# A change to a kernel

A Trainium2 kernel in Tile. Each change is traced through the code before it is run; then its result is given, and at the end why.

## The inputs

From the reference program:

~~~python
D_MODEL = 1024
BATCH = 1
SEQ = 512
DEPTH = 2
A_GROUPS = 8
A_GROUP_DIM = 64
A_WIDTH = A_GROUPS * A_GROUP_DIM
A_CHUNK = 128
B_HEADS = 8
B_HEAD_DIM = 64
B_WIDTH = B_HEADS * B_HEAD_DIM
B_BRANCHES = ((128, 1), (512, 4), (2048, 16))
B_BLOCK = 128
C_HEADS = 4
C_DK = 128
C_DV = 256
C_GATE_RANK = 16
C_TAU = 16.0
C_CHUNK = 64
D_FF = 2816
CONV_W = 3
EPS = 1e-6
NEG = -1e30
N_EVEN = (DEPTH + 1) // 2
N_ODD = DEPTH // 2
EVEN_IN = 2 * A_WIDTH + 3 * B_WIDTH
ODD_IN = 2 * C_HEADS * C_DK + 2 * C_HEADS * C_DV + C_GATE_RANK
N_HEADS_ATTN = 8
HEAD_DIM = 64
N_KV_GROUPS = 2
HEADS_PER_GROUP = N_HEADS_ATTN // N_KV_GROUPS
D_ATTN = N_HEADS_ATTN * HEAD_DIM
D_KV = N_KV_GROUPS * HEAD_DIM
D_CONV = D_MODEL - D_ATTN
CONV_WIDTH = 3
CMP_BLOCK = 32
CMP_STRIDE = 16
CMP_OVERLAP = CMP_BLOCK // CMP_STRIDE
CMP_HIDDEN = 256
SEL_BLOCK = 64
SEL_RATIO = SEL_BLOCK // CMP_STRIDE
N_SELECT = 16
WINDOW = 512
Q_BLOCK = 128
ROPE_THETA = 500000.0
ROPE_DIM = HEAD_DIM // 4
NEG_INF = -1e30
def setup_inputs(seed=0):
    out = dict(first_inputs(seed))
    for name, value in second_inputs(seed + 1).items():
        if name != "x":
            out[name + "_2"] = value
    return out
def setup_inputs(seed=0):
    import zlib
    import numpy as np
    out = dict(_drawn_inputs(seed))
    spreads = {}
    factors = {'ev_a_ln_b': 8.0,
     'ev_q_g': 5.195,
     'ev_k_g': 4.489,
     'ffn_conv_b': 4.357,
     'cmp_pe_k_2': 8.0,
     'cmp_pe_v_2': 2.941,
     'ffn2_norm_post_2': 2.714}
    for name, (base, spread) in spreads.items():
        noise = np.random.default_rng([zlib.crc32(name.encode()), seed]).standard_normal(out[name].shape)
        drawn = base * np.exp(spread * noise) if base else spread * noise
        out[name] = __import__('jax').numpy.asarray(drawn.astype(out[name].dtype))
    for name, factor in factors.items():
        out[name] = (out[name] * factor).astype(out[name].dtype)
    return out
~~~

## The kernel

This version passes the check below. Parts that the changes do not touch are left out, as marked.

~~~python
from contextlib import ExitStack
import heapq
import math
from itertools import chain
import concourse.bass as bass
import concourse.tile as tile
from concourse import mybir
F32 = mybir.dt.float32
F32R = mybir.dt.float32r
I32 = mybir.dt.int32
AF = mybir.ActivationFunctionType
ALU = mybir.AluOpType
AX = mybir.AxisListType
S = 512
D = 1024
NT = 4
# ... lines 17 to 22 left out
HALF = [slice(0, 512), slice(512, 1024)]
def tok(t):
    return slice(t * 128, t * 128 + 128)
class Core:
    def __init__(self, ctx, tc):
        self.tc, self.nc = tc, tc.nc
        pool = lambda name, **k: ctx.enter_context(tc.tile_pool(name=name, **k))
        self.const = pool("const", bufs=1)
# ... lines 31 to 37 stand in the diff
        self.mhalf = self.const.tile([128, 1], F32, name="mhalf")
        self.nc.vector.memset(self.mhalf, -0.5)
        self.x = [self.res.tile([128, D], F32, name=f"x{t}") for t in range(NT)]
        self.ready, self.raws = [], []
        self.clk, self.seq, self.queue, self.inside = 0.0, 0, [], False
    def after(self, us, fn, tag=None):
        self.seq += 1
        heapq.heappush(self.queue, (self.clk + us, self.seq, tag, fn))
    def pop(self):
        fn = heapq.heappop(self.queue)[3]
        was, self.inside = self.inside, True
        fn()
        self.inside = was
    def tick(self):
        while not self.inside and self.queue and self.queue[0][0] <= self.clk:
            self.pop()
    def ensure(self, tag):
        while any(e[2] == tag for e in self.queue):
            self.pop()
    def flush(self):
        while self.queue:
            self.pop()
    def mm(self, out, a, b, start, stop, us=None, loose=False):
        r = self.nc.tensor.matmul(out, a, b, start=start, stop=stop, skip_group_check=loose)
        n = 1
        for d in b.shape[1:]:
            n *= d
        self.clk += us if us is not None else max(n, 128) * 0.42e-3
        self.tick()
        return r
    def tr(self, out, src):
        self.clk += 0.109
        self.nc.tensor.transpose(out, src, self.ident)
        self.tick()
    def mm3(self, out, a, b, start, stop):
        self.mm(out, a[0], b[0], start, False)
        self.mm(out, a[0], b[1], False, False)
        return self.mm(out, a[1], b[0], False, stop)
    def bank(self, shape=(128, 512)):
        return self.psum.tile(list(shape), F32, name="ps")
# ... lines 78 to 84 stand in the diff
        raw = self.wraw.tile(list(shape), F32, name="raw")
        self.nc.sync.dma_start(raw, ap)
        return raw
    def split_to(self, hi, lo, src):
        r = self.nc.scalar.copy(hi, src)
        self.nc.vector.tensor_sub(lo, src, hi.bitcast(F32))
        return r.ins
    def piece(self, src):
        hi = self.wsp.tile(list(src.shape), F32R, name="wh")
        lo = self.wsp.tile(list(src.shape), F32R, name="wl")
        self.split_to(hi, lo, src)
        return hi, lo
    def rstd(self, ss, n, w, k=1.0):
        nc = self.nc
        r = self.tiny.tile([128, w], F32, name="rstd")
        nc.vector.tensor_scalar(r, ss, 1.0 / (n * k * k), EPS / (k * k), op0=ALU.mult, op1=ALU.add)
        nc.gpsimd.tensor_tensor(r, r, self.mhalf.to_broadcast([128, w]), op=ALU.pow)
        return r
    def new_xt(self):
        self.xh = self.big([128, KB, S], F32R, "xth")
        self.xl = self.big([128, KB, S], F32R, "xtl")
    def put_x(self, t, b, ps):
        dst = (slice(None), slice(4 * b, 4 * b + 4), tok(t))
        self.put = self.split_to(self.xh[dst], self.xl[dst], ps)
    def inv(self, ss, eps):
        nc = self.nc
        m = self.tiny.tile([128, 1], F32, name="rstd")
        nc.gpsimd.tensor_scalar(m, ss[:, 0:1], ss[:, 1:2], eps, op0=ALU.add, op1=ALU.add)
        nc.gpsimd.tensor_tensor(m, m, self.mhalf, op=ALU.pow)
        return m
    def norm_in(self, t, g, wait, put, acc=None):
        nc = self.nc
        x = self.x[t]
        acc = acc or [self.bank() for _ in range(2)]
        xp = self.tmp.tile([128, D], F32, name="xn")
        ss = self.tiny.tile([128, 2], F32, name="ss2")
        for b in range(2):
            nc.scalar.activation(acc[b], x[:, HALF[b]], AF.Square, scale=1.0 / 32, accum_out=ss[:, b:b + 1])
        nc.gpsimd.tensor_mul(xp[:, HALF[1]], x[:, HALF[1]], g[:, HALF[1]])
        r = self.inv(ss, EPS)
        nc.vector.scalar_tensor_tensor(xp[:, HALF[0]], x[:, HALF[0]], r, g[:, HALF[0]], op0=ALU.mult, op1=ALU.mult)
        nc.scalar.activation(xp[:, HALF[1]], xp[:, HALF[1]], AF.Copy, scale=r)
        def pe():
            for b in range(2):
                ps = self.bank((128, 4, 128))
                for j in range(4):
                    self.tr(ps[:, j], xp[:, tok(4 * b + j)])
                put(t, b, ps)
        self.after(wait, pe, ("xt", t))
    def new_forms(self):
# ... lines 135 to 137 left out
        for n in ("11", "12", "22", "s1", "s2", "s3", "s4"):
            f = self.mid([128, 2, 4, 256], F32R, "f" + n)
            self.forms[n] = f[:, 0], f[:, 1]
        self.forms["21"] = self.forms["s4"]
    def put_forms(self, t, b, ps):
        nc = self.nc
        c = tok(t // 2)
        q = [self.raw4[:, j, :, c] for j in range(4)]
        def form(n, src):
            self.split_to(self.forms[n][0][:, :, c], self.forms[n][1][:, :, c], src)
        if t % 2 == 0:
            form(("11", "12")[b], ps)
            nc.scalar.copy(q[b], ps)
        elif b == 0:
            self.a21 = ps
            form("21", ps)
            nc.scalar.copy(q[2], ps)
# ... lines 155 to 172 left out
        hs, ws, raw = [], [], None
# ... lines 174 to 222 left out
        raw = self.load(w[:, c0:c0 + n].rearrange("(k p) c -> p k c", p=128), (128, KB, n))
        w2 = [self.piece(raw[:, 4 * q:4 * q + 4]) for q in range(2)]
        ps = self.bank()
# ... lines 226 to 230 left out
        raw = self.load(w[:, 0:256].rearrange("(k p) c -> p k c", p=128), (128, KB, 256))
# ... lines 232 to 238 left out
        raw = self.load(w[:, p * 256:p * 256 + 256].rearrange("(k p) c -> p k c", p=128), (128, KB, 256))
# ... lines 240 to 250 left out
    def ffn(self, wg, wu, wd, finish, conv=None, late=4):
# ... lines 252 to 269 left out
        live = {}
# ... lines 271 to 284 left out
        def middle(m):
# ... lines 286 to 290 left out
            nc.scalar.copy(s.q[0][1], half(s.a, 0))
            prod(s.a, 0, "s3", s.w[7], False)
            nc.scalar.copy(s.q[1][0], half(s.a, 0))
# ... lines 294 to 297 left out
        def last(m):
            _, n, p = todo[m]
            s = live.pop(m)
# ... lines 301 to 304 left out
            else:
                gate(p)
        def gate(p):
            g = gr[:, p % 4]
            if conv is None:
                nc.scalar.activation(g, g, AF.Silu)
            else:
                c = self.tmp.tile([128, 2, S], F32, name="xn")
                for j in range(2):
                    f = 2 * p + j
                    nc.scalar.activation(c[:, j], g[:, j], AF.Identity, bias=cw[:, 3, f:f + 1], scale=cw[:, 2, f:f + 1])
                    for e in (1, 2):
                        nc.vector.scalar_tensor_tensor(c[:, j, e:], g[:, j, :S - e], cw[:, 2 - e, f:f + 1], c[:, j, e:],
                                                       op0=ALU.mult, op1=ALU.add)
                nc.scalar.activation(g, c, AF.Silu)
        self.need_x(0, 2)
        ws = [self.ready.pop() if self.ready else self.plain_weights(wg), self.plain_weights(wu)]
        ps = [[self.bank() for _ in range(2)] for _ in range(2)]
# ... lines 323 to 330 left out
        for n in range(2):
            for j in range(2):
                src = ps[n][j].rearrange("p (e a c) -> p a e c", e=2, a=2)
                dst, g = [d.rearrange("p (a e c) -> p a e c", a=2, e=2) for d in (hp(0)[:, j], gr[:, 0, j])]
                if n:
                    nc.vector.tensor_mul(dst, src, g)
                else:
                    nc.scalar.copy(g, src)
            if not n:
                gate(0)
        while self.sums:
            self.sums.pop(0)()
        for m in range(len(todo)):
            first(m)
            if m:
                last(m - 1)
            middle(m)
        last(len(todo) - 1)
        jit = [self.mid([128, 2, 2, S], F32R, "jit") for _ in range(2)]
        def part(f):
            q = jit[f // 2 % 2][:, f % 2]
            self.split_to(q[:, 0], q[:, 1], h3[f // 8][:, f % 8])
            return q[:, 0], q[:, 1]
        self.outproj(wd, FB, part, late, finish)
    def stack_q(self, q2, t, pt):
        nc = self.nc
        for e in range(2):
            src = pt[e * 64:e * 64 + 64]
            nc.scalar.copy(q2[0:64, e::2, tok(t)], src)
            nc.vector.tensor_sub(q2[64:128, e::2, tok(t)], src, q2[0:64, e::2, tok(t)].bitcast(F32))
# ... lines 361 to 405 stand in the diff
        def turn():
            if s1:
                s2.append(s1.pop(0)())
            if len(s2) > 1 or not s1:
                s2.pop(0)()
            if fill is not None:
                fill(share)
        for m, u in enumerate(units):
            if u.before is not None:
                u.before()
            s1.append(scores(m, u))
            if len(s1) >= depth:
                turn()
            elif lead:
                fill(lead)
        while s1 or s2:
            turn()
def gained(k, hi, lo, src, g):
    k.nc.scalar.activation(hi, src, AF.Copy, scale=g)
    k.nc.vector.scalar_tensor_tensor(lo, src, g, hi.bitcast(F32), op0=ALU.mult, op1=ALU.subtract)
class Finish:
# ... lines 427 to 434 left out
    def __call__(self, t, acc):
        k, nc = self.k, self.k.nc
        x = k.x[t]
        if self.mix is not None:
            yc, rs = self.mix
            for b in range(2):
                nc.vector.scalar_tensor_tensor(acc[b], acc[b], rs[:, t:t + 1], yc[:, t, HALF[b]],
                                               op0=ALU.mult, op1=ALU.add)
# ... lines 443 to 445 left out
        else:
            post = self.buf[:, 0]
            sq = k.tmp.tile([128, D], F32, name="xn")
            ss = k.tiny.tile([128, 2], F32, name="ss2")
            for b in range(2):
                nc.scalar.activation(sq[:, HALF[b]], acc[b], AF.Square, scale=1 / (32 * self.scale),
                                     accum_out=ss[:, b:b + 1])
            nc.vector.tensor_mul(acc[0], acc[0], post[:, HALF[0]])
            r = k.inv(ss, EPS / self.scale ** 2)
            nc.vector.tensor_mul(acc[1], acc[1], post[:, HALF[1]])
            for b in range(2):
                nc.vector.scalar_tensor_tensor(x[:, HALF[b]], acc[b], r, x[:, HALF[b]], op0=ALU.mult, op1=ALU.add)
                if self.out is not None:
                    nc.sync.dma_start(self.out[tok(t), HALF[b]], x[:, HALF[b]])
# ... lines 460 to 465 left out
class Bank:
    def __init__(self, tile):
        self.tile, self.last = tile, None
class Unit:
    def __init__(self, **k):
        self.gate = self.done = self.before = None
        self.start = self.stop = True
        self.__dict__.update(k)
def go(gen):
    for _ in gen:
        pass
def even_mixer(k, p, late, finish):
    nc, tc = k.nc, k.tc
    cst = k.mid([128, 1928], F32, "cst")
    cut = {}
    at = 0
    for n, w in (("ln_g", 512), ("ln_b", 512), ("q_g", 64), ("k_g", 64)):
        cut[n] = cst[:, at:at + w]
# ... lines 484 to 486 left out
        cut[n] = cst[:, at:at + w]
# ... lines 488 to 493 left out
    def ev_v(t, ps):
# ... lines 495 to 501 left out
        nc.vector.tensor_scalar(g, g, mv[:, 0:1], r, op0=ALU.subtract, op1=ALU.mult)
        nc.vector.tensor_mul(g, g, lg)
        nc.vector.tensor_add(g, g, lb)
        k.split_to(vnh[:, t], vnl[:, t], g)
# ... lines 506 to 509 left out
    def chunk(f):
        ps = k.bank((128, 2, 4, 64))
        for e in range(2):
            g = 2 * f + e
            c = slice(g * 64, g * 64 + 64)
# ... lines 515 to 518 left out
    q2 = k.big([128, 8, S], F32R, "q2")
    kn = k.mid([128, NT, 8, 64], F32, "kn")
    def qk_norm(ps, g, dst):
# ... lines 522 to 524 left out
        ss = k.tiny.tile([128, 8], F32, name="ss8")
        nc.vector.reduce_sum(ss, sq.rearrange("p (h c) -> p h c", h=8), axis=AX.X)
        r = k.rstd(ss, 64, 8)
        nc.vector.tensor_mul(dst, p3, r.unsqueeze(2).to_broadcast([128, 8, 64]))
        nc.vector.tensor_mul(dst, dst, g.unsqueeze(1).to_broadcast([128, 8, 64]))
    def ev_q(t, ps):
        qn = k.tmp.tile([128, 8, 64], F32, name="xn")
        qk_norm(ps, gq, qn)
        def pe():
            pt = k.bank((128, 4, 128))
            for j in range(4):
                k.tr(pt[:, j], qn[:, 2 * j:2 * j + 2])
            k.stack_q(q2, t, pt)
# ... lines 538 to 540 left out
    kk = k.mid([128, 2, 2, S], F32R, "kk")
    def keys(h):
        kd = k.tmp.tile([128, NT, 2, 64], F32, name="xn")
        nc.gpsimd.tensor_copy(kd, kn[:, :, h].unsqueeze(2).to_broadcast([128, NT, 2, 64]))
        def pe():
            pk = k.bank()
            for t in range(NT):
                k.tr(pk[:, tok(t)], kd[:, t])
            k.split_to(kk[:, h % 2, 0], kk[:, h % 2, 1], pk)
# ... lines 550 to 552 left out
    vh, vl = vhl[:, 0], vhl[:, 1]
    go(k.proj_tok(p["w_in"], 2048, 512, lambda t, ps: k.split_to(vh[:, t], vl[:, t], ps)))
    k.flush()
    oT = k.mid([128, NT, 512], F32, "oT")
    ug = k.mid([128, NT, 512], F32, "ug")
    sr = k.mid([128, 4, S], F32, "sr")
    pr = k.mid([128, 4, S], F32R, "pr")
    units, kf = [], {}
    for h in range(8):
        po = Bank(None)
        def out(po=po):
            if po.tile is None:
                po.tile = k.bank()
            return po
        def done(po=po, h=h):
# ... lines 568 to 574 stand in the diff
            if i == 0 and h < 7:
                u.before = lambda h=h: kf.update({h + 1: keys(h + 1)})
            if i == 2 and h < 7:
                u.before = lambda h=h: kf[h + 1]()
            units.append(u)
    rest = k.proj_tok(p["w_in"], 0, 512, lambda t, ps: nc.scalar.copy(ug[:, t], ps), tok_outer=True)
    owed = [0.0]
    def fill(us):
        owed[0] += us
        while owed[0] > 0:
            at = k.clk
            if next(rest, 0) is not None:
                break
            owed[0] -= k.clk - at
    k.attend(units, mask8, [sr[:, j] for j in range(4)], [(pr[:, 2 * j], pr[:, 2 * j + 1]) for j in range(2)],
             nc.vector, fill=fill, share=0.45, lead=1.0, depth=4)
    go(rest)
    k.flush()
    for t in range(NT):
        with tc.issue_after(k.exp):
            nc.scalar.activation(ug[:, t], ug[:, t], AF.Gelu)
        nc.vector.tensor_mul(mx[:, t], mx[:, t], ug[:, t])
    ha = k.big([128, 8, S], F32R, "ha")
    for f in range(4):
        pt = k.bank()
        for t in range(NT):
            k.tr(pt[:, tok(t)], mx[:, t, tok(f)])
        k.split_to(ha[:, f], ha[:, 4 + f], pt)
    hs = k.big([128, 8, S], F32R, "hs")
    def part(f):
# ... lines 605 to 607 left out
        k.split_to(hh, hl, oT[:, f - 4])
        return hh, hl
    k.outproj(p["w_out"], 8, part, late, finish, order=[4, 5, 0, 1, 2, 3, 6, 7])
def gla_mixer(k, p, late, finish):
# ... lines 612 to 616 left out
    sm = k.small(4 + 48)
# ... lines 618 to 620 left out
    def ev_v(t, ps, c):
        nc.scalar.copy(v[:, t, c:c + 512], ps)
    go(k.proj_tok(p["w_in"], 1024, 512, lambda t, ps: ev_v(t, ps, 0), tok_outer=True))
    b = k.mid([128, 4, S], F32, "b")
    la = k.mid([128, 4, S], F32, "la")
    ga = k.tmp.tile([16, S], F32, name="xn")
    def ev_ga(ps):
        nc.scalar.copy(ga, ps[:16])
        k.after(2, log_a, "ga")
    def log_a():
        pre = []
        for h in range(4):
            ps = k.bank()
            k.mm(ps, wa[:, tok(h)], ga, True, True, us=0.86)
# ... lines 635 to 639 left out
        for h in range(4):
            for t in range(NT):
                nc.vector.tensor_tensor_scan(b[:, h, tok(t)], k.ones.to_broadcast([128, 128]), la[:, h, tok(t)], 0.0,
                                             op0=ALU.mult, op1=ALU.add)
# ... lines 644 to 649 left out
    def exps(h):
# ... lines 651 to 653 left out
        mid, end = bh[:, :, 63], bh[:, :, 127]
# ... lines 655 to 675 left out
    vh, qs = vq[:, 0:1024], (vq[:, 1024:1536], vq[:, 1536:2048])
    kb = k.mid([128, 2048], F32R, "kp")
    kp, vl = kb[:, 0:1024].rearrange("p (e c) -> p e c", e=2), kb[:, 1024:2048]
# ... lines 679 to 686 left out
    def cols(z, h, n):
        return z[0][:, n * h:n * h + n], z[1][:, n * h:n * h + n]
    def scores(t):
        ps = k.bank((128, 4, 128))
# ... lines 691 to 721 left out
    def outs(t):
        for g in range(2):
# ... lines 724 to 730 left out
            ss = k.tiny.tile([128, 2], F32, name="ss2")
# ... lines 732 to 742 left out
    half_done, whole, oT = set(), [], []
    def stage(t):
# ... lines 745 to 750 left out
        else:
            oT.extend([k.mid([128, 4, S], F32R, "o" + n) for n in "hhll"])
            while whole:
                k.after(1, whole.pop(0), "turn")
# ... lines 755 to 758 left out
    def ev_r(t, ps, c):
# ... lines 760 to 767 left out
        if c:
            if oT:
                k.after(2, lambda: turn(t), "turn")
            else:
                whole.append(lambda: turn(t))
    def turn(t):
        for g in range(2):
            ps = k.bank((128, 4, 128))
            for j in range(4):
                k.tr(ps[:, j], r[g][:, t, tok(j)])
            k.split_to(oT[g][:, :, tok(t)], oT[2 + g][:, :, tok(t)], ps)
# ... lines 779 to 784 left out
    k.outproj(p["w_out"], 8, lambda f: (oT[f // 4][:, f % 4], oT[2 + f // 4][:, f % 4]), late, finish)
NCMP = 31
def rope_tables(k, pos, inv_freq):
    nc = k.nc
    c16 = k.const.tile([128, NT, 16], F32, name="c16")
    s16 = k.const.tile([128, NT, 16], F32, name="s16")
    pi = k.tmp.tile([128, NT], I32, name="xn")
    nc.sync.dma_start(pi, pos.rearrange("o (t p) -> p (o t)", p=128))
    wk = k.mid([128, 128], F32, "wk")
# ... lines 794 to 799 left out
    nc.vector.tensor_scalar(q, ang, 1.0 / (2 * math.pi), None, op0=ALU.mult)
# ... lines 801 to 803 left out
    for bits in (5, 13, 21, None):
        c = rest if bits is None else math.floor(rest * 2.0 ** bits) / 2.0 ** bits
        rest -= c
        nc.vector.scalar_tensor_tensor(r, q, -c, part, op0=ALU.mult, op1=ALU.add)
        part = r
    lim = 3.1415925
    nc.vector.tensor_scalar(r, r, -lim, lim, op0=ALU.max, op1=ALU.min)
    nc.scalar.activation(s16[:, :, 8:16], r, AF.Sin)
    nc.vector.tensor_scalar(s16[:, :, 0:8], s16[:, :, 8:16], -1.0, None, op0=ALU.mult)
    nc.scalar.activation(r, r, AF.Abs)
    nc.vector.tensor_scalar(r, r, -1.0, math.pi / 2, op0=ALU.mult, op1=ALU.add)
# ... lines 815 to 821 stand in the diff
    c16, s16 = cs
    cst = k.mid([128, 2048], F32, "cst")
    at = [0]
    def cell(*sh):
        n = math.prod(sh)
        c = cst[:, at[0]:at[0] + n]
        at[0] += n
        if len(sh) > 1:
            names = "abcd"[:len(sh)]
            c = c.rearrange(f"p ({' '.join(names)}) -> p {' '.join(names)}", **dict(zip(names, sh)))
        return c
    small = {}
    for n, sh in (("pe", (2, 16)), ("cw", (3, 4)), ("gn", (8,)), ("cm", (NT, NCMP)), ("rv", (1,)), ("causal", (640,))):
        small[n] = cell(*sh)
        nc.sync.dma_start(small[n], p[n])
    causal = small["causal"]
    w2k, w2v = cell(2, 2, 64), cell(2, 64)
# ... lines 839 to 853 stand in the diff
    kds = [z.rearrange("p (g e c) -> p g e c", g=2, e=2) for z in ring]
    scs = [z.rearrange("p (h n) -> p h n", h=8) for z in ring]
    count = [0]
    def rope(x, t, nh):
        a, b = ra[:, :nh], rb[:, :nh]
        g = nc.gpsimd
        bc = lambda z, c0, c1: z[:, t, c0:c1].unsqueeze(1).to_broadcast([128, nh, c1 - c0])
        g.tensor_mul(a, x[:, :, 0:16], bc(c16, 0, 16))
# ... lines 862 to 864 left out
    def keys(t, src, kind):
        kd = kds[count[0] % 4]
        count[0] += 1
        nc.scalar.copy(kd, src.rearrange("p (g c) -> p g c", g=2).unsqueeze(2).to_broadcast([128, 2, 2, 64]))
        rope(kd.rearrange("p g e c -> p (g e) c"), t, 4)
        def pe():
            ps = k.bank((128, 4, 128))
            for g in range(2):
                k.tr(ps[:, g], kd[:, g])
            k.split_to(kk[0][:, 2 * kind:2 * kind + 2, tok(t)], kk[1][:, 2 * kind:2 * kind + 2, tok(t)],
                       ps[:, :2])
        k.after(3, pe, ("kk", t))
    def ev_b(t, ps):
        cd = k.tmp.tile([128, 4, 2, 64], F32, name="xn")
        nc.scalar.copy(cd, ps[:, 0:256].rearrange("p (g c) -> p g c", g=4).unsqueeze(2).to_broadcast([128, 4, 2, 64]))
        def pe():
            pk = k.bank((128, 4, 128))
            for c in range(4):
                k.tr(pk[:, c], cd[:, c])
            c0 = t * 128
            nc.scalar.copy(k2[0:64, :, c0:c0 + 128], pk[0:64])
            e = 1 if t == 0 else 0
# ... lines 887 to 893 stand in the diff
        f = k.tmp.tile([128, 16, 2, NCMP], F32, name="xn")
        for g in range(2):
            for u in range(2):
                src = k2[:, 2 * kind + g, 16 * u:496 + 16 * u].rearrange("p (n l e) -> p l n e", n=NCMP, l=8)
                nc.vector.tensor_add(f[:, 8 * u:8 * u + 8, g], src[:, :, :, 0],
                                     small["pe"][:, kind, 8 * u:8 * u + 8].unsqueeze(2).to_broadcast([128, 8, NCMP]))
        dst = k.mid([128, 16, 2, 2 * NCMP], F32R, "flat")
        k.split_to(dst[:, :, 0], dst[:, :, 1], f.rearrange("p l g n -> p l (g n)"))
        flat[kind] = dst
    def flats2():
        k.ensure("k2")
        flats(0)
        flats(1)
# ... lines 907 to 913 stand in the diff
    go(k.proj_tok(w_in, 1024, 280, ev_c, tok_outer=True))
    def ev_a(t, ps):
        rq = k.tmp.tile([128, 8, 64], F32, name="xn")
        nc.scalar.copy(rq, ps.rearrange("p (h c) -> p h c", h=8))
        def raw():
            pt = k.bank((128, 4, 128))
            for j in range(4):
                k.tr(pt[:, j], rq[:, 2 * j:2 * j + 2])
            nc.scalar.copy(qr[:, :, tok(t)], pt)
            rope(rq, t, 8)
            k.after(3, turned, ("q", t))
        def turned():
            pt = k.bank((128, 4, 128))
            for j in range(4):
                k.tr(pt[:, j], rq[:, 2 * j:2 * j + 2])
            k.stack_q(q2, t, pt)
        k.after(1, raw, ("q", t))
    nc.gpsimd.memset(kc, 0.0)
    def hidden(kind, w1):
        ps = k.bank()
        for q in range(2):
            raw = k.load(w1[q * 1024:q * 1024 + 1024].rearrange("(l p) c -> p l c", p=128), (128, 8, 256))
            for r in range(4):
                w = k.piece(raw[:, 2 * r:2 * r + 2])
                for l in range(2):
                    m = 8 * q + 2 * r + l
                    f = flat[kind][:, m].rearrange("p e c -> p (e c)")
                    k.mm(ps[:124, :256], f, w[0][:, l], m == 0, False)
                    k.mm(ps[:124, :256], f, w[1][:, l], False, m == 15)
                    yield
        h = k.tmp.tile([124, 256], F32, name="xn")
        nc.scalar.copy(h, ps[:124, :256])
        k.after(6, lambda: turned_h(kind, h), "pc")
    def turned_h(kind, h):
        hk = (hk0, hk1)[kind]
        ps = k.bank((128, 2, 2, 62))
        for c in range(2):
            k.clk += 0.21
            nc.tensor.transpose(ps[:, c].rearrange("p e n -> p (e n)"), h[:, tok(c)], k.ident[:124, :124])
        nc.scalar.copy(hk, ps[:, :, 0])
# ... lines 954 to 956 left out
        v.tensor_scalar(hu, hu, 0.044715, 1.0, op0=ALU.mult, op1=ALU.add)
# ... lines 958 to 961 left out
        if kind == 0:
# ... lines 963 to 969 left out
        k.after(14, comp_k if kind == 0 else lambda: comp_v(hv), "pc")
    def comp_k():
        ps = k.bank((128, 2, NCMP))
        for c in range(2):
            k.mm(ps, w2k[:, c], hk0[:, c], c == 0, c == 1, us=0.21)
        nc.vector.tensor_copy(kc[0:64, :, 0:NCMP], ps[0:64])
        nc.scalar.copy(kc[64:128, :, NCMP:62], ps[64:128])
        for t in range(NT):
            k.after(3 + 4 * t, lambda t=t: comp_scores(t), "pc")
    def comp_v(hv):
        for g in range(2):
# ... lines 981 to 987 stand in the diff
        for j in range(4):
            k.mm(ps[:, j, 0:62], qr[:, j, tok(t)], kc[:, j // 2], True, True, us=0.21)
        sc = scs[t]
        nc.gpsimd.memset(sc[:, :, NCMP:32], 0.0)
        s4 = sc.rearrange("p (j e) n -> p j e n", j=4)[:, :, :, 0:NCMP]
        nc.vector.tensor_add(s4, ps[:, :, 0:62].rearrange("p j (e n) -> p j e n", e=2),
                             small["cm"][:, t].unsqueeze(1).unsqueeze(1).to_broadcast([128, 4, 2, NCMP]))
# ... lines 995 to 1002 left out
        nc.vector.tensor_mul(den, den, gs[:, t].rearrange("p (h b) -> p h b", b=3)[:, :, 0])
        if t == 0:
            nc.vector.tensor_scalar(den, den, small["rv"], None, op0=ALU.mult)
        nc.vector.tensor_mul(s3, s3, den.unsqueeze(2).to_broadcast([128, 8, NCMP]))
        def turn():
            ps = k.bank((128, 2, 128))
            for g in range(2):
                k.tr(ps[:, g], sc[:, 4 * g:4 * g + 4])
            nc.scalar.copy(pc[:, :, tok(t)], ps)
        k.after(12, turn, "pc")
    q2 = k.big([128, 8, S], F32R, "q2")
    qr = k.mid([128, 4, S], F32, "qr")
    go(k.proj_tok(w_in, 0, 512, ev_a, tok_outer=True))
    k.ensure("fl")
    def others():
        conv = conv_steps(k, p, small["cw"], small["gn"], w_in)
        for n, _ in enumerate(chain(hidden(0, p["w1_k"]), hidden(1, p["w1_v"]))):
# ... lines 1020 to 1025 left out
    owed = [0.0]
    def fill(us):
        owed[0] += us
        while owed[0] > 0:
            at = k.clk
            if next(rest, 0) is not None:
                break
            owed[0] -= k.clk - at
# ... lines 1034 to 1042 stand in the diff
        def out(po=po):
# ... lines 1044 to 1086 stand in the diff
    ss = k.bank()
    for t in range(NT):
        k.mm(ss[:, t:t + 1], oq[:, tok(t)], k.ones, True, True, us=0.06)
    finish.mix = p["yc"], k.rstd(ss[:, 0:NT], 512, NT)
    def part(f):
        gained(k, hs[:, f, 0], hs[:, f, 1], oT[:, f], small["gn"][:, f:f + 1])
        return hs[:, f, 0], hs[:, f, 1]
    k.outproj(p["w_out"], 4, part, late, finish)
def squares(k, acc, src, first):
    if first:
        k.nc.scalar.activation(acc, src, AF.Square)
    else:
        sq = k.tmp.tile([128, S], F32, name="xn")
        k.nc.scalar.activation(sq, src, AF.Square)
        k.nc.gpsimd.tensor_add(acc, acc, sq)
def conv_steps(k, p, cw, gn, w_in):
    nc = k.nc
    cv = k.mid([128, 4, S], F32, "cv")
    for f in range(4):
# ... lines 1106 to 1109 left out
        u = k.tmp.tile([128, S], F32, name="xn")
        nc.scalar.copy(u, keep["c"])
# ... lines 1112 to 1115 left out
        for j in (1, 2):
            nc.vector.scalar_tensor_tensor(y[:, j:], u[:, :S - j], cw[:, 2 - j, f:f + 1], y[:, j:],
                                           op0=ALU.mult, op1=ALU.add)
        yield from k.proj_feat(w_in, 1304 + 128 * f, 128, lambda ps: ev(ps, "b"))
        nc.vector.tensor_mul(y, keep["b"], y)
        for e in ((), (0, 1), (2,), (3,))[f]:
            squares(k, p["sq"], cv[:, e], e == 0)
    yc = p["yc"] = k.big([128, NT, D], F32, "yc")
    hc = k.big([128, 4, 2, S], F32R, "hc")
    ws, rs = [], []
    for e in range(2):
        raw = k.load(p["w_out"][512 + 256 * e:768 + 256 * e].rearrange("(k p) c -> p k c", p=128), (128, 2, D))
# ... lines 1128 to 1130 left out
    def norm():
        ss = k.bank()
        for t in range(NT):
            k.mm(ss[:, t:t + 1], p["sq"][:, tok(t)], k.ones, True, True, us=0.06)
        rs.append(k.rstd(ss[:, 0:NT], 512, NT))
    k.after(3, norm, "cn")
    for t in range(NT):
        for b in range(2):
            ps = k.bank()
            for f in range(4):
                k.mm3(ps, (hc[:, f, 0, tok(t)], hc[:, f, 1, tok(t)]), ws[f][b], f == 0, f == 3)
                yield
            k.ensure("cn")
            nc.scalar.activation(yc[:, t, HALF[b]], ps, AF.Copy, scale=rs[0][:, t:t + 1])
LATE = 4
DEPTH = 2
FFN_N = ("w_gate", "w_up", "w_down")
def program(tc, a, out):
    with ExitStack() as ctx:
# ... lines 1150 to 1152 left out
        load_x(0)
        k.ident = k.const.tile([128, 128], F32, name="ident")
        nc.sync.dma_start(k.ident, a["ident"])
        g = k.mid([128, D], F32, "g0")
        nc.sync.dma_start(g, rows(a["norm_mix_g"][0], D))
        for q in range(2):
            k.raws.append(k.load_rows(a["ev_w_in"], q, 512, 512))
            load_x(1 + q)
# ... lines 1161 to 1166 stand in the diff
                k.put_x(t, b, ps)
                if b and t < NT - 1:
                    with tc.issue_after(k.put):
                        begin(t + 1)
            k.norm_in(t, g, 4 if t else 0, put)
        begin(0)
        for l in range(DEPTH):
            fin = Finish(k, pre=a["norm_ffn_g"][l], forms=True)
# ... lines 1175 to 1189 left out
        for l in range(DEPTH):
# ... lines 1191 to 1195 left out
            p.update(cm=a["cm"], rv=a["rv"], causal=a["causal"])
# ... lines 1197 to 1199 left out
            last = l + 1 == DEPTH
            fin = Finish(k, post=a["ffn2_norm_post_2"][l], scale=0.5, out=out if last else None,
                         pre=None if last else a["ffn1_norm_pre_2"][l + 1], forms=True)
            if not last:
# ... lines 1204 to 1206 left out
def arrays(i):
# ... lines 1208 to 1230 left out
    a["ident"] = np.eye(128, dtype=np.float32)
    a["low"] = (r[:, None] <= r).astype(np.float32)
    d = r[:, None] - (np.arange(640) - 384)
    times = sum(((d >= 0) & (d <= w) & (d % s == 0)).astype(int) for w, s in ((128, 1), (512, 4), (2048, 16)))
# ... lines 1235 to 1255 left out
~~~

## The check

Each version is built for the chip and then run in the instruction-level simulator with its race detector on. The run must end, and the outputs must be finite and agree with the reference within bounds. A version can fail by a data race, a semaphore race, a deadlock, NaN or inf, wrong values, a read of memory that it has not written, or a refusal by the build. The simulator fills memory that was never written with NaN and refuses most reads of bytes that still belong to an earlier tile. Tile gives a tile its slot at its first write; tiles of one tag take their slots in the order in which the code first writes them, while other ready work may be reordered; a deadlock over slots is found when the kernel is built.

## Change 1, to the kernel above

~~~diff
--- before.py
+++ after.py
@@ -31,7 +31,7 @@
         self.res = pool("res", bufs=1)
         self.arena = pool("arena", bufs=1)
         self.wraw = pool("wraw", bufs=2)
-        self.wsp = pool("wsp", bufs=11)
+        self.wsp = pool("wsp", bufs=9)
         self.tmp = pool("tmp", bufs=2)
         self.tiny = pool("tiny", bufs=3)
         self.psum = pool("psum", bufs=8, space=bass.MemoryType.PSUM)
@@ -78,7 +78,7 @@
     def big(self, shape, dtype=F32, name="big"):
         return self.arena.tile(list(shape), dtype, name=name, tag="big", bufs=4)
     def mid(self, shape, dtype=F32, name="mid"):
-        return self.arena.tile(list(shape), dtype, name=name, tag="mid", bufs=7)
+        return self.arena.tile(list(shape), dtype, name=name, tag="mid", bufs=8)
     def small(self, n, name="sm"):
         return self.arena.tile([128, n], F32, name=name, tag="sm", bufs=1)
     def load(self, ap, shape):
@@ -361,45 +361,66 @@
     def attend(self, units, mask8, srings, prings, scaler, depth=3, fill=None, share=0.0, lead=0.0):
         nc = self.nc
         ns, np_ = len(srings), len(prings)
+        count = [0]
         def scores(m, u):
-            n = max(256, (u.i + 1) * 128)
+            ss = [probed(u, i) for i in u.tiles]
+            return lambda: probs(m, u, ss)
+        def probed(u, i):
+            n = max(256, (i + 1) * 128)
             ps = self.bank()
-            self.mm(ps[:, :n], u.q, u.kh[:, :n], True, False)
-            self.mm(ps[:, :n], u.q, u.kl[:, :n], False, True)
-            s = srings[m % ns]
+            self.mm(ps[:, :n], u.q(i), u.kh[:, :n], True, False)
+            self.mm(ps[:, :n], u.q(i), u.kl[:, :n], False, True)
+            s = srings[count[0] % ns]
+            count[0] += 1
             nm = self.tiny.tile([128, 1], F32, name="nm")
             den = self.tiny.tile([128, 1], F32, name="den")
-            m0 = 384 - 128 * u.i
+            m0 = 384 - 128 * i
             nc.vector.tensor_tensor_reduce(out=s[:, :n], in0=ps[:, :n], in1=mask8[:, m0:m0 + n], scale=-0.125,
                                            scalar=3e38, op0=ALU.add, op1=ALU.min, accum_out=nm)
             self.exp = nc.scalar.activation(s[:, :n], s[:, :n], AF.Exp, bias=nm, scale=-1.0, accum_out=den).ins
             rec = self.tiny.tile([128, 1], F32, name="rec")
             nc.vector.reciprocal(rec, den)
-            p = s[:, :(u.i + 1) * 128]
+            p = s[:, :(i + 1) * 128]
             if u.gate is None:
                 scaler.tensor_scalar(p, p, rec, None, op0=ALU.mult)
             else:
-                scaler.tensor_scalar(p, p, rec, u.gate, op0=ALU.mult, op1=ALU.mult)
-            return lambda: probs(m, u, s)
-        def probs(m, u, s):
-            pt = self.bank()
-            for j in range(u.i + 1):
-                self.tr(pt[:, tok(j)], s[:, tok(j)])
+                scaler.tensor_scalar(p, p, rec, u.gate(i), op0=ALU.mult, op1=ALU.mult)
+            return s
+        def probs(m, u, ss):
             hi, lo = prings[m % np_]
-            n = (u.i + 1) * 128
-            self.split_to(hi[:, :n], lo[:, :n], pt[:, :n])
-            return lambda: values(u, hi, lo)
-        def values(u, hi, lo):
+            cols, at, pt = [], 0, None
+            def cut(a, b):
+                self.split_to(hi[:, a:b], lo[:, a:b], pt[:, :b - a])
+            for j in range(u.tiles[-1] + 1):
+                if at % 512 == 0:
+                    if at:
+                        cut(at - 512, at)
+                    pt = self.bank()
+                cols.append((j, at))
+                for i, s in zip(u.tiles, ss):
+                    if i >= j:
+                        self.tr(pt[:, at % 512:at % 512 + 128], s[:, tok(j)])
+                        at += 128
+            cut((at - 1) // 512 * 512, at)
+            return lambda: values(u, hi, lo, cols)
+        def values(u, hi, lo, cols):
             po = u.out()
-            dst = po.tile[:64, tok(u.i)]
             with ExitStack() as st:
                 if po.last is not None:
                     st.enter_context(self.tc.issue_after(po.last.ins))
-                for j in range(u.i + 1):
-                    vh, vl = u.v(j)
-                    self.mm(dst, vh, hi[:, tok(j)], u.start and j == 0, False, us=0.056)
-                    self.mm(dst, vh, lo[:, tok(j)], False, False, us=0.056)
-                    po.last = self.mm(dst, vl, hi[:, tok(j)], False, u.stop and j == u.i, us=0.056)
+                for j, at in cols:
+                    i = max(j, u.tiles[0])
+                    n = (u.tiles[-1] + 1 - i) * 128
+                    dst, c, d = slice(i * 128, i * 128 + n), slice(at, at + n), u.start and j == 0
+                    v = u.v(j)
+                    if v[0].shape[-1] == 64:
+                        self.mm(po.tile[:64, dst], v[0], hi[:, c], d, False, us=0.056)
+                        self.mm(po.tile[:64, dst], v[0], lo[:, c], False, False, us=0.056)
+                        po.last = self.mm(po.tile[:64, dst], v[1], hi[:, c], False, u.stop and i == j, us=0.056)
+                    else:
+                        self.mm(po.tile[:, dst], v[0], hi[:, c], d, False, us=0.109, loose=True)
+                        po.last = self.mm(po.tile[:64, dst], v[1], lo[:, c], False, u.stop and i == j,
+                                          us=n / 128 * 0.056, loose=True)
             if u.done is not None:
                 u.done()
         s1, s2 = [], []
@@ -568,7 +589,7 @@
             b = (h % 2) * 64
             nc.scalar.copy(oT[b:b + 64, h // 2], po.tile[:64])
         for i in range(NT):
-            u = Unit(q=q2[:, h, tok(i)], kh=kk[:, h % 2, 0], kl=kk[:, h % 2, 1], i=i, out=out,
+            u = Unit(q=lambda i, h=h: q2[:, h, tok(i)], kh=kk[:, h % 2, 0], kl=kk[:, h % 2, 1], tiles=(i,), out=out,
                      v=lambda j, h=h: (vh[:, j, h * 64:h * 64 + 64], vl[:, j, h * 64:h * 64 + 64]))
             if i == 3:
                 u.done = done
@@ -815,7 +836,7 @@
     nc.scalar.activation(c16[:, :, 0:8], r, AF.Sin)
     nc.vector.tensor_copy(c16[:, :, 8:16], c16[:, :, 0:8])
     return c16, s16
-EARLY = 3
+EARLY = 5
 def hybrid_mixer(k, p, cs, late, finish):
     nc, tc = k.nc, k.tc
     w_in = p["w_in"]
@@ -839,15 +860,16 @@
     for e in range(2):
         nc.sync.dma_start(w2k[:, :, e], p["w2_k"].rearrange("(c p) d -> p c d", p=128))
     nc.sync.dma_start(w2v, p["w2_v"].rearrange("(c p) d -> p c d", p=128))
-    gs, kc, vc, hk0 = cell(NT, 24), cell(2, 62), cell(2, 64), cell(2, 62)
+    gs, kc, hk0 = cell(NT, 24), cell(2, 62), cell(2, 62)
+    vc = w2k.rearrange("p a b c -> p a (b c)")
     rab = cell(2, 8, 16)
     ra, rb = rab[:, 0], rab[:, 1]
     hu, hk1 = [rab.rearrange("p a b c -> p (a b c)")[:, n:n + 124].rearrange("p (c n) -> p c n", c=2)
                for n in (0, 124)]
     k2 = k.mid([128, 4, S], F32, "k2")
     kkt = k.big([128, 2, 4, S], F32R, "kk")
-    vvt = k.mid([128, 2, NT, 2, 128], F32R, "vv")
-    kk, vv = (kkt[:, 0], kkt[:, 1]), (vvt[:, 0], vvt[:, 1])
+    vv = k.mid([128, NT, 2, 2, 2, 64], F32R, "vv")
+    kk = kkt[:, 0], kkt[:, 1]
     misc = k.mid([128, 2048], F32, "misc")
     pc = misc[:, 0:1024].rearrange("p (g s) -> p g s", g=2)
     ring = [misc[:, 1024 + 256 * e:1280 + 256 * e] for e in range(4)]
@@ -887,7 +909,7 @@
             nc.vector.tensor_copy(k2[64:128, :, c0 + e - 1:c0 + 127], pk[64:128, :, e:])
         k.after(1.5, pe, "k2")
         keys(t, ps[:, 256:384], 0)
-        k.split_to(vv[0][:, t, 0], vv[1][:, t, 0], ps[:, 384:512])
+        k.split_to(vv[:, t, 0, :, 0], vv[:, t, 0, :, 1], ps[:, 384:512].rearrange("p (g c) -> p g c", g=2))
     go(k.proj_tok(w_in, 512, 512, ev_b, tok_outer=True))
     flat = {}
     def flats(kind):
@@ -907,7 +929,7 @@
     k.after(4, flats2, "fl")
     def ev_c(t, ps):
         keys(t, ps[:, 0:128], 1)
-        k.split_to(vv[0][:, t, 1], vv[1][:, t, 1], ps[:, 128:256])
+        k.split_to(vv[:, t, 1, :, 0], vv[:, t, 1, :, 1], ps[:, 128:256].rearrange("p (g c) -> p g c", g=2))
         nc.scalar.activation(gs[:, t], ps[:, 256:280], AF.Exp, scale=-1.0)
         nc.vector.tensor_scalar(gs[:, t], gs[:, t], 1.0, None, op0=ALU.add)
         nc.vector.reciprocal(gs[:, t], gs[:, t])
@@ -981,7 +1003,9 @@
             ps = k.bank()
             for c in range(2):
                 k.mm(ps[:, :64], hv[:, c, g], w2v[:, c], c == 0, c == 1, us=0.43)
-            nc.vector.tensor_copy(vc[:, g], ps[:, :64])
+            for e in range(2):
+                nc.vector.tensor_scalar(vc[:, g, 64 * e:64 * e + 64], ps[:, :64], k.pairs[:, e:e + 1], None,
+                                        op0=ALU.mult)
     def comp_scores(t):
         k.ensure(("q", t))
         ps = k.bank((128, 4, 128))
@@ -1034,9 +1058,15 @@
     p["sq"] = misc[:, 1536:2048]
     oT = k.mid([128, 4, S], F32, "oT")
     oq = misc[:, 1024:1536]
-    pr = k.mid([128, 4, S], F32R, "pr")
+    pr = [k.mid([128, 2, 1024], F32R, "pr") for _ in range(2)]
     sr = k.mid([128, 4, S], F32, "sr")
     units, early = [], []
+    def comp(j):
+        g, r = j // 2, slice(64 * (j % 2), 64 * (j % 2) + 64)
+        ps = k.bank()
+        k.mm(ps, vc[r, g], pc[r, g], True, True, us=0.86)
+        nc.vector.tensor_add(oT[:, j], ps, oT[:, j])
+        squares(k, oq, oT[:, j], j == 0)
     for h in range(8):
         g, b = h // 4, (h % 2) * 64
         po = Bank(None)
@@ -1044,43 +1074,30 @@
             if po.tile is None:
                 po.tile = k.bank()
             return po
-        def comp(ps, start, h=h, g=g):
-            a = 32 * (h % 4)
-            k.mm(ps[:64], vc[a:a + 32, g], pc[a:a + 32, g], start, True, us=0.86)
-        def done(po=po, h=h, b=b, comp=comp):
+        def done(po=po, h=h, b=b):
             dst = oT[b:b + 64, h // 2]
-            if h < EARLY:
-                nc.scalar.copy(dst, po.tile[:64])
-                early.append((dst, comp))
-                return
-            k.ensure("pc")
-            while early:
-                ps = k.bank()
-                o, c = early.pop()
-                c(ps, True)
-                nc.vector.tensor_add(o, ps[:64], o)
-                if not early:
-                    for j in range(EARLY // 2):
-                        squares(k, oq, oT[:, j], j == 0)
-            with tc.issue_after(po.last.ins):
-                comp(po.tile, False)
             nc.scalar.copy(dst, po.tile[:64])
+            nc.vector.tensor_add(dst, po.tile[64:], dst)
             if h % 2:
-                squares(k, oq, oT[:, h // 2], False)
-        for i in range(NT):
+                early.append(h // 2)
+            if h >= EARLY:
+                k.ensure("pc")
+                while early:
+                    comp(early.pop(0))
+        for tiles in ((0, 1), (2, 3)):
             for kind in range(2):
-                u = Unit(q=q2[:, h, tok(i)], kh=kk[0][:, 2 * kind + g], kl=kk[1][:, 2 * kind + g], i=i, out=out,
-                         gate=gs[:, i, 3 * h + 1 + kind:3 * h + 2 + kind], start=False, stop=False,
-                         v=lambda j, kind=kind, g=g: tuple(z[:, j, kind, g * 64:g * 64 + 64] for z in vv))
-                if i == 0 and kind == 0:
-                    u.start = True
+                u = Unit(q=lambda i, h=h: q2[:, h, tok(i)], kh=kk[0][:, 2 * kind + g], kl=kk[1][:, 2 * kind + g],
+                         tiles=tiles, out=out, start=kind == 0, stop=kind == 1,
+                         gate=lambda i, c=3 * h + 1 + kind: gs[:, i, c:c + 1],
+                         v=lambda j, kind=kind, g=g: (vv[:, j, kind, g].rearrange("p e c -> p (e c)"),
+                                                      vv[:, j, kind, g, 0]))
                 if h == 0 and kind == 0:
-                    u.before = lambda i=i: [k.ensure(z) for z in (("q", i), ("kk", i), ("kk", max(i, 1)))]
-                if i == NT - 1 and kind == 1:
-                    u.stop, u.done = h < EARLY, done
+                    u.before = lambda t=tiles: [k.ensure(z) for z in sum(((("q", i), ("kk", i)) for i in t), ())]
+                if tiles[0] and kind == 1:
+                    u.done = done
                 units.append(u)
-    k.attend(units, causal, [sr[:, j] for j in range(4)], [(pr[:, 2 * j], pr[:, 2 * j + 1]) for j in range(2)],
-             nc.gpsimd, fill=fill, share=1.3, depth=4)
+    k.attend(units, causal, [sr[:, j] for j in range(4)], [(pr[j][:, 0], pr[j][:, 1]) for j in range(2)],
+             nc.gpsimd, fill=fill, share=2.6, depth=2)
     go(rest)
     k.flush()
     hs = k.big([128, 4, 2, S], F32R, "hs")
@@ -1161,6 +1178,10 @@
         load_x(3)
         k.ones = k.const.tile([128, 1], F32, name="ones")
         nc.vector.memset(k.ones, 1.0)
+        k.pairs = k.const.tile([128, 2], F32, name="pairs")
+        nc.vector.memset(k.pairs, 0.0)
+        for j in range(4):
+            nc.vector.memset(k.pairs[32 * j:32 * j + 32, j % 2:j % 2 + 1], 1.0)
         k.new_xt()
         def begin(t):
             def put(_, b, ps):
~~~

### Trace

1. The hunks in order.
   - `wsp` goes from 11 to 9 bufs, and tag "mid" from 7 to 8.
   - `attend` takes several query tiles per unit: `probed`, a new packing in `probs`, and stacked values with N up to 256.
   - `even_mixer` units use `tiles=(i,)` and a callable q.
   - `EARLY` becomes 5. `vc` becomes a view of `w2k`. `vv` becomes [128, NT, 2, 2, 2, 64] with hi and lo side by side.
   - `comp_v` writes `vc` through the mask `k.pairs`. `pr` becomes two "mid" tiles [128, 2, 1024].
   - `comp(j)` runs per head pair with K=64 rows. `done` adds the two halves of the bank.
   - `k.pairs` is a new const tile, [128, 2].

2. Space. A mid slot is 2048 fp32 = 8192 bytes, as `misc`, `vv` and `jit` show; "f11" is [128,2,4,256] = 2048 elements. A wsp piece is `raw[:, 4 * q:4 * q + 4]` with n=128, so 4*128*4 = 2048 bytes, and its hi and lo tiles take 4096 together. Two fewer pieces free 8192 and one more mid takes 8192. The net change is zero apart from `pairs`, 8 bytes of data plus padding. The SBUF padding is 32 bytes per partition in the usual reading, and `ones` and `mhalf` have the same size. `pr` tile: 2*1024*4 = 8192, which fits the slot. The base total cannot be formed from the printed lines.

3. wsp with 9 slots: can it deadlock? The `w2` and `ws` holders are mostly in left-out lines. `conv_steps` has `ws` for w_out: 2 raws of [128,2,D], with four f and two halves implied by `ws[f][b]`. If each piece is [128, D] it is 4096 bytes, hi and lo, four f: 8 slots. These stay live over 8 output groups; `hidden` may also call `piece` meanwhile (2 slots per call). The order of `others()` is in left-out lines. With 8 held, one slot is left, so a hi/lo pair allocated meanwhile would need 10. In the earlier code 11 slots allowed that pair; 9 would allow it only if hidden has ended. Does waiting for a slot deadlock? The held slots are freed by the conv matmuls; whether hidden's pieces are interleaved before the last conv matmul in the code is the question. That hinges on lines 1020 to 1025, left out. `hidden` reads `flat`, and `enumerate(chain(hidden...))` with `n` suggests `next(conv)` steps interleaved. hidden yields 32 times per kind, 64 in all; the conv first yields through four features of projections, then the 32 output steps. Not decidable here.

4. The mid ring with 8 slots in `hybrid_mixer`. First-write order: cst, k2, vv, misc, flat, flat, qr, oT, pr, pr, sr, cv, with qr placed by `ev_a` after flats. Before: cst, k2, vv, misc, flat0, flat1, qr = 7, then cv, oT, pr, sr reuse k2, flat0, flat1 and one more. Live through attention: cst, vv, misc, oT, pr, sr = 6, plus k2/flat/qr/cv early. Now live through attention: cst, vv, misc, oT, pr0, pr1, sr = 7, plus one passing slot.

5. Can that one extra slot be short? During attention the fill runs hidden (flat0, flat1), conv (cv) and comp_scores (qr). Need at unit 0: sr and pr0. Tiles of one tag are first written in code order. Old: sr is needed at the first scores while cst, vv, misc, flat0, flat1, qr held 6 of 7, the seventh being k2's freed slot. sr took that; then pr needed another, at unit 3, after fill had passed through hidden(0) and freed flat0. New: cst, vv, misc, flat0, flat1, qr = 6, two left (k2's and the eighth). sr takes one, pr0 the next, and pr1 needs a release of flat0. With `depth=2`, unit 0 scores, unit 1 scores, then `turn` runs probs of unit 0, writing pr0. Then `fill(2.6)`. Then unit 2 scores and `turn`: probs of unit 1 writes pr1. Between them only about 2.6 us of fill has been issued, unless `rest` was advanced before. Where cv stands also matters.

6. The same count for the old code. Unit 0 to 3 scores, then turn: probs unit 0 writes pr, the second new tile of the ring after sr. At that time no `fill` had run (lead is 0, so `fill(lead)` is skipped). So sr took the slot of k2 and pr needed another with flat0, flat1 and qr live. With 7 slots that is 6+1+1 = 8, unless a slot was free. The passing code therefore implies that something is released before `pr` takes its slot: other ready work may be reordered ahead, or the `others()` generator may be stepped first in the left-out lines 1020 to 1025, or hidden(0) ends earlier. `go(k.proj_tok(w_in, 0, 512, ev_a...))` and `k.ensure("fl")` come first, and `rest` may be a mixture. The passing code had 8 demands at that point without fill, so the count of step 5 may be one too high, or hidden has run partly, or other ready work is reordered ahead. In the new code the demand there is pr0 with 8 slots, one better; pr1 then comes one turn later, needing 9 in that count where 8 in 7 passed. The offset is equal: one over in each. A tile released in the old code before pr is released here before pr1. The oT write comes later at h=0's done, when u.tiles (2,3) kind 1 finishes. Old oT order: after 8 units and about 5 turns of 1.3 fill; new: after 4 units and 3 or so turns of 2.6. Old turns before done of head 0 (unit 7): values of unit 7 run in the turn where s2 exceeds 1. Turn 1 is at m=3; values of unit u run at turn u+2; unit 7 at turn 9, after 8 fills of 1.3 = 10.4 us. New: unit 3 at turn 5, after 4 fills of 2.6 = 10.4 us. Equal pacing, so cv/oT demands come at the same place.

7. `pr` ring bytes. For tiles (2,3): j=0,1,2 give two blocks each, j=3 one: 7*128 = 896 ≤ 1024. For (0,1): j=0 two blocks, j=1 one: 384. In `probs`, at=0 opens a bank; pairs advance by 256, so at j=2 at=512: cut(0,512), new bank; j=2 at 512 and 640, j=3 at 768. End: cut((895)//512*512=512, 896), pt[:, :384]. The test `at % 512 == 0` is made only per j; with pairs never crossing 512 inside a j this holds. `even_mixer` with single tiles: i=3, at=512 at the end, cut(0,512). Good.

8. `values`, tiles (2,3): j=0: i=2, n=256, dst 256:512, c=0:256. j=3: i=3, n=128, dst 384:512, c=768:896. Block order i ascending matches. Single tile i=2, j=0: i=max(0,2)=2, n=128; stop `i == j` at j=2. For (2,3) stop at j=2 and j=3: at j=2 the stop applies to 256:512, then j=3 adds on 384:512 with start false; stop has no effect on the hardware, and `loose` skips the group check.

9. Start flags. For hybrid, start=kind==0 and j==0, so tiles (0,1) start columns 0:256, and (2,3) start columns 256:512 later. The Trainium skill's PSUM page says first_mm clears the bits of the whole bank on the quadrants written. When (2,3) starts, the columns 0:256 are complete: kind 1 of (0,1) was issued earlier, and `issue_after` keeps PE order between units. Data stays. Does comp accumulate later? No, it now has its own bank. In `even_mixer` start per tile i is as before.

10. First matmul writes 128 partitions (vh|vl times hi), the second 64 rows (vh times lo). `v[0]` = [p, 128] hi then lo: top gets vh·hi, bottom vl·hi. `v[1]` must be vh for vh·lo: `vv[:, j, kind, g, 0]` is vh. Correct; in the even branch v[1] is vl with hi, also correct. The (32-row quadrant × column) bits set for all 128 rows on the first, so the second adds.

11. Gate and q: lambdas bind h and c as defaults; `kind` inside v too. `start=kind == 0` evaluated at once. `u.before` for h==0: tiles (0,1) ensure q0, kk0, q1, kk1. Scores n=max(256,...): covers keys 0:256, both ready; (2,3) likewise. For vv no deferral exists.

12. `srings`: 4 rings, two per unit. Unit m+2 rewrites rings of unit m at its scores. With depth 2: at m=1 turn runs probs of unit 0; m=2 scores reuse rings 0,1 after the transposes. In order. `tiny` tiles "rec" have 3 bufs, consumed at once.

13. PSUM: `probs` uses two banks in a row with earlier ones released by splits; units hold at most po plus another head's po. No new held bank.

14. `done`: `nc.vector.tensor_add(dst, po.tile[64:], dst)` has one PSUM and one SBUF input, dst at partition b, PSUM at 64; fp32 legal. A single SBUF input raises no quadrant issue. po.tile read by scalar then vector, ordered through dst.

15. `comp(j)`: vc rows 64*(j%2), K=64, M=128 out on a full bank. The row must stack heads 2j, 2j+1: `pc` partition = 32*(head in group)+n, from `k.tr(ps[:, g], sc[:, 4*g:4*g+4])`. Rows 0:64 are heads 0,1; `pairs` column e is 1 on rows 32*j with j%2==e. Even head rows give columns 0:64, odd 64:128, matching oT halves. The old vc was the unmasked copy on 32-row groups, so hv repeats over 4 groups. Row tile base 64 with K=64 is legal.

16. `vc` aliases `w2k` [128,2,2,64] → [p,2,128]. comp_v writes it; w2k is last read by comp_k. The "pc" events: hidden(0) first, then turned_h +6, comp_k +14; hidden(1) later in the chain, comp_v after its own delays. Both are pushed in code order with the same delays, so comp_k is popped first, even under `ensure`: `ensure` pops by time. Kind 0 is queued first and its comp_k at clk+14. Under ensure the clk does not advance; turned_h(1) could be popped, then comp_k and comp_v at times in order of seq. comp_k comes first. Tile tracks the WAR.

17. `EARLY = 5`: h=5 done runs ensure("pc") then comp(0), comp(1), comp(2) with early [0,1,2]; h=6 nothing; h=7 comp(3). `squares` first at j=0. oq is misc ring 1024:1536, whose scs rings are used by comp_scores before, finished by ensure("pc"). `p["sq"]` uses 1536:2048 as before.

18. `split_to` into `vv[:, t, 0, :, 0]` is [p,2,64], ps viewed [p,2,64]: matching. `k.pairs` memsets at partitions 0,32,64,96, before use. Cells: removing 128 from cst only shrinks it.

19. The one place left open is the wsp cut from 11 to 9 and the release order, with deciding lines left out; no printed line shows a cycle. The riskiest new access is `vc` over `w2k`, closed by the heap order comp_k before comp_v. The forecast is a pass, with a slot deadlock as the remaining risk.

Verdict before the run: it passes the check (chance of passing: 77 in 100).

### Result

The version passed the check.

## Why change 1 passed

A near version deadlocked:

~~~text
DeadlockException: Deadlock detected!
Tile sm_6190 (needed by I-6191, InstDMACopy from kernel.py::620) is waiting for a slot of tag 'sm' (without tag= or offset=, a tile's tag is its name) of pool 'arena' (bufs=1); all of that tag's slots are held by sm_2396.
Tile fs3_2225 (needed by I-2646, InstTensorCopy from kernel.py::89) is waiting for a slot of tag 'mid' of pool 'arena' (bufs=6); all of that tag's slots are held by f11_2220, f12_2221, f22_2222, fs1_2223, fs2_2224, fs4_2226.
[cut]
~~~

From that version to this one (the hunks that bear on the fault; 11 others are left out):

~~~diff
--- before.py
+++ after.py
@@ -79,5 +79,5 @@
         return self.arena.tile(list(shape), dtype, name=name, tag="big", bufs=4)
     def mid(self, shape, dtype=F32, name="mid"):
-        return self.arena.tile(list(shape), dtype, name=name, tag="mid", bufs=6)
+        return self.arena.tile(list(shape), dtype, name=name, tag="mid", bufs=8)
     def small(self, n, name="sm"):
         return self.arena.tile([128, n], F32, name=name, tag="sm", bufs=1)
@@ -1035,7 +1059,13 @@
     oT = k.mid([128, 4, S], F32, "oT")
     oq = misc[:, 1024:1536]
-    pr = k.mid([128, 4, S], F32R, "pr")
+    pr = [k.mid([128, 2, 1024], F32R, "pr") for _ in range(2)]
     sr = k.mid([128, 4, S], F32, "sr")
     units, early = [], []
+    def comp(j):
+        g, r = j // 2, slice(64 * (j % 2), 64 * (j % 2) + 64)
+        ps = k.bank()
+        k.mm(ps, vc[r, g], pc[r, g], True, True, us=0.86)
+        nc.vector.tensor_add(oT[:, j], ps, oT[:, j])
+        squares(k, oq, oT[:, j], j == 0)
     for h in range(8):
         g, b = h // 4, (h % 2) * 64
~~~

The easiest place to break was the "mid" ring. `new_forms` asks for seven tiles of that tag: `for n in ("11", "12", "22", "s1", "s2", "s3", "s4")`, each `self.mid([128, 2, 4, 256], F32R, "f" + n)`. The near version had `bufs=6`. Its message names six holders (f11, f12, f22, fs1, fs2, fs4) and one waiter, fs3: the seven forms themselves, one slot short. That all seven are live together comes from the message; the readers in `ffn` are mostly left out.

The rule comes from the message and the check's slot rule: a tile takes its slot at first write, and a cycle over slots is refused at build. The other wait, of sm_6190 on sm_2396 with `bufs=1`, is likely a consequence, since the "sm" tag is the same in both versions.

The version before this change had `bufs=7`, exactly enough. This one has `bufs=8`: the forms fit, and the attention phase gets a slot for the second `pr` tile of `pr = [k.mid([128, 2, 1024], F32R, "pr") for _ in range(2)]`. Whether 7 would also have sufficed with two `pr` tiles is not run.

On a chip. No chip run of this version is shown, and a pass in the simulator leaves that open.

The trace in hindsight. The forecast was right, but no step counted the seven forms; steps 4 to 6 counted only the attention phase.
Step 2: "Two fewer pieces free 8192" and the net change of zero hold: without tag= or offset=, a tile's tag is its name, so `wh` and `wl` each have their own `bufs` slots, and at 2048 bytes a tile two fewer bufs free 4*2048 = 8192 bytes, which the added mid slot takes.
Step 3: "hidden yields 32 times per kind, 64 in all" is false: 2*4*2 = 16 per kind, 32 in all. Its "a hi/lo pair allocated meanwhile would need 10" is false: hi and lo do not share the 9 slots.
Step 4: "oT, pr, pr, sr" as first-write order is false: `scores` writes `sr` before `probs` writes `pr`, and `done` writes `oT` after both. Its "cst, k2, vv, misc" is false too: `ev_b` writes `misc` (through `keys`) and `vv` before the deferred `pe` writes `k2`.
Step 5: "after fill had passed through hidden(0)" is false for the first `pr` write: no `fill` precedes it, as step 6 finds.
Step 6: "about 5 turns" is false: 8 fills precede values of unit 7. "3 or so turns" is false too: 4 fills precede values of the new unit 3, as the step's own later count has it.
Step 16: "Under ensure the clk does not advance" is false: the popped functions call `mm` and `tr`, or add to `k.clk` themselves; the order of comp_k before comp_v holds all the same.
Step 3 (wsp interleaving) and step 6 ("implies that something is released before") rested on left-out lines and inference; step 15's repeated `hv` too. The pass settles the wsp and mid slot doubts for this build.

To carry over. When a change alters the `bufs` of a shared tag, count the tiles live together in every phase that uses the tag, including phases the change does not otherwise touch, such as the seven forms here.
